# A change to a kernel

A Trainium2 kernel in raw Bass. Each change is traced through the code before it is run; then its result is given, and at the end why.

## The inputs

From the reference program:

~~~python
D_MODEL = 1024
BATCH = 1
SEQ = 512
DEPTH = 2
DEC_BATCH = 8
DEC_SEQ = 4
PAST_LEN = 1024
PAGE_SIZE = 128
N_RET_LAYERS = DEPTH // 2
N_ATTN_LAYERS = DEPTH - N_RET_LAYERS
RET_HEADS = 4
RET_DK = D_MODEL // RET_HEADS
RET_DV = 2 * D_MODEL // RET_HEADS
RET_CHUNK = 128
N_HEADS = 16
N_KV_HEADS = 4
HEAD_DIM = 64
GROUP = N_HEADS // N_KV_HEADS
WINDOW = 128
D_FF = ((8 * D_MODEL // 3 + 255) // 256) * 256
ROPE_THETA = 10000.0
EPS = 1e-6
NEG_INF = -1e30
kernel_name = "yoco_retention_swa_sink_decoder_step"
_drawn_inputs = setup_inputs
def setup_inputs(seed: int = 0) -> dict:
    key = jax.random.key(seed)
    ks = jax.random.split(key, 20)
    f32 = jnp.float32
    res = (2.0 * DEPTH) ** -0.5
    w_cache = min(WINDOW, PAST_LEN)
    nrm = lambda k, shape, s: jax.random.normal(k, shape, f32) * s
    return {
        "x_prompt": nrm(ks[0], (BATCH, SEQ, D_MODEL), 1.0),
        "x_sample": nrm(ks[1], (DEC_BATCH, DEC_SEQ, D_MODEL), 1.0),
        "state_ret": nrm(ks[2], (N_RET_LAYERS, DEC_BATCH, RET_HEADS, RET_DK, RET_DV), 0.1),
        "cache_k": nrm(ks[3], (DEC_BATCH, w_cache, N_KV_HEADS, HEAD_DIM), 1.0),
        "cache_v": nrm(ks[4], (DEC_BATCH, w_cache, N_KV_HEADS, HEAD_DIM), 1.0),
        "ln_ret": 1.0 + nrm(ks[5], (N_RET_LAYERS, D_MODEL), 0.02),
        "w_ret_in": nrm(ks[6], (N_RET_LAYERS, D_MODEL, 2 * RET_HEADS * RET_DK + 2 * RET_HEADS * RET_DV), D_MODEL ** -0.5),
        "w_ret_out": nrm(ks[7], (N_RET_LAYERS, RET_HEADS * RET_DV, D_MODEL), res * (RET_HEADS * RET_DV) ** -0.5),
        "ln_ffn": 1.0 + nrm(ks[8], (DEPTH, D_MODEL), 0.02),
        "w_ffn_in": nrm(ks[9], (DEPTH, D_MODEL, 2 * D_FF), D_MODEL ** -0.5),
        "w_ffn_out": nrm(ks[10], (DEPTH, D_FF, D_MODEL), res * D_FF ** -0.5),
        "ln_kv": 1.0 + nrm(ks[11], (D_MODEL,), 0.02),
        "w_kv": nrm(ks[12], (D_MODEL, 2 * N_KV_HEADS * HEAD_DIM), D_MODEL ** -0.5),
        "k_norm": 1.0 + nrm(ks[13], (HEAD_DIM,), 0.02),
        "ln_attn": 1.0 + nrm(ks[14], (N_ATTN_LAYERS, D_MODEL), 0.02),
        "w_q": nrm(ks[15], (N_ATTN_LAYERS, D_MODEL, N_HEADS * HEAD_DIM), D_MODEL ** -0.5),
        "q_norm": 1.0 + nrm(ks[16], (N_ATTN_LAYERS, HEAD_DIM), 0.02),
        "sinks": nrm(ks[17], (N_ATTN_LAYERS, N_HEADS), 0.5),
        "w_o": nrm(ks[18], (N_ATTN_LAYERS, N_HEADS * HEAD_DIM, D_MODEL), res * (N_HEADS * HEAD_DIM) ** -0.5),
    }
def setup_inputs(seed=0):
    import zlib
    import numpy as np
    out = dict(_drawn_inputs(seed))
    spreads = {}
    factors = {'ln_ffn': 5.123,
     'ln_kv': 7.949,
     'k_norm': 7.92,
     'ln_attn': 31.042,
     'q_norm': 26.661,
     'sinks': 200.0}
    for name, (base, spread) in spreads.items():
        noise = np.random.default_rng([zlib.crc32(name.encode()), seed]).standard_normal(out[name].shape)
        drawn = base * np.exp(spread * noise) if base else spread * noise
        out[name] = jnp.asarray(drawn.astype(out[name].dtype))
    for name, factor in factors.items():
        out[name] = (out[name] * factor).astype(out[name].dtype)
    return out
~~~

## The kernel

This version passes the check below. Parts that the changes do not touch are left out, as marked.

~~~python
from contextlib import ExitStack
import numpy as np
import concourse.bass as bass
from concourse import mybir
F32 = mybir.dt.float32
F32R = mybir.dt.float32r
ACT = mybir.ActivationFunctionType
ALU = mybir.AluOpType
AX = mybir.AxisListType
P = 128
D = 1024
KT = D // P
B, TD = 8, 4
NS_TOK = B * TD
SEQ = 512
NCH = SEQ // P
T = NS_TOK + SEQ
HT = T // 2
RH, DK, DV = 4, 256, 512
FF = 2816
NH, NKV, HD = 16, 4, 64
# ... lines 22 to 26 left out
RET_BLOCKS = 16
RET_FIRST = 4
N_FFN0 = RH * RET_BLOCKS
FFN_BLOCKS = sum(2 * p + KT for p in ROUNDS)
N_ATT = N_FFN0 + FFN_BLOCKS
# ... lines 32 to 34 left out
C_REP4 = 512
# ... lines 36 to 39 left out
C_EPS = C_BMASK + 8
C_SEL = C_EPS + 1
C_TS = C_SEL + 4 * 32
C_MASK = C_TS + 4 * 32
NC_FIX = C_MASK + 256
G_RET, G_FFN0, G_FFN1, G_KV, G_ATT, G_KN, G_QN = 0, 8, 16, 24, 32, 40, 41
G_SINK = 42
G_SINKS = G_SINK + NH
NG = G_SINKS + NKV
# ... lines 49 to 59 left out
A_QT, A_KTT, A_VT, A_COSA, A_SINA = 0, 4352, 5440, 6720, 7264
A_KCT, A_VCACHE, A_NRM, A_SMASK = 7808, 9856, 11904, 14080
A_KC = (11904, 12928)
A_S, A_PT = (11904, 12960), 6720
A_PS, A_PPT = (7808, 8832, 11904), (12960, 9856)
# ... lines 65 to 67 left out
S_AT = ((1, 0), (4, 0), (5, 0), (4, 384))
# ... lines 69 to 76 left out
class Index:
    def __init__(self, c, *terms):
        self.c, self.terms = c, terms
    def __add__(self, n):
        return Index(self.c + n, *self.terms)
    def loop(self, stride, i):
        return Index(self.c, *self.terms, (stride, i))
    def half(self):
        return Index(self.c // 2, *[(s // 2, i) for s, i in self.terms])
    def times(self, m):
        return Index(self.c * m, *[(s * m, i) for s, i in self.terms])
    @property
    def v(self):
        out = self.c
        for s, i in self.terms:
            out = i * s + out
        return out
class Chain:
    def __init__(self, eng, sem):
        self.eng, self.sem, self.at = eng, sem, Index(0)
        self.k = 0
    def link(self, ins):
        ins.then_inc(self.sem, 1)
        self.k += 1
        self.eng.wait_ge(self.sem, (self.at + self.k).v)
# ... lines 102 to 110 left out
BIAS = 4
OUT_BIAS = 2
def build(nc, A):
    with ExitStack() as ctx:
        sb = lambda n, s, d=F32: ctx.enter_context(nc.sbuf_tensor(n, s, d))
        sem = lambda n: ctx.enter_context(nc.semaphore(n))
        x = sb("x", [P, KT, T])
        xg_hi, xg_lo = sb("xg_hi", [P, KT, T], F32R), sb("xg_lo", [P, KT, T], F32R)
        pr_hi, pr_lo = sb("pr_hi", [P, KT, T], F32R), sb("pr_lo", [P, KT, T], F32R)
        w_raw = sb("w_raw", [P, 2, BLK])
        w_hi, w_lo = sb("w_hi", [P, 4, BLK], F32R), sb("w_lo", [P, 4, BLK], F32R)
        rstd, sqsum, sq = sb("rstd", [P, T]), sb("sqsum", [P, T]), sb("sq", [P, T])
        rstd_tok = sb("rstd_tok", [P, 8])
        cst, gain = sb("cst", [P, NC_FIX]), sb("gain", [P, NG])
        arena = sb("arena", [P, ARENA])
        s_hi, s_lo = sb("s_hi", [P, 2, DV], F32R), sb("s_lo", [P, 2, DV], F32R)
        v_stack = sb("v_stack", [P, DV], F32R)
# ... lines 128 to 133 stand in the diff
        w_hi_done, w_lo_done, blocks = sem("w_hi_done"), sem("w_lo_done"), sem("blocks")
        gain_in, cst_in, table_in = sem("gain_in"), sem("cst_in"), sem("table_in")
        xg_hi_done, xg_lo_done = sem("xg_hi_done"), sem("xg_lo_done")
        pg_hi_done, pg_lo_done = sem("pg_hi_done"), sem("pg_lo_done")
        x_done, sumsq_done = sem("x_done"), sem("sumsq_done")
        stat_mm, stat_sqrt, rstd_done = sem("stat_mm"), sem("stat_sqrt"), sem("rstd_done")
        gp_chain, v_chain, a_chain = sem("gp_chain"), sem("v_chain"), sem("a_chain")
        x_in, x_squared, dec_in = [sem(f"x_in{k}") for k in range(KT // 2)], sem("x_squared"), sem("dec_in")
        v_sum, v_evac, v_centred = sem("v_sum"), sem("v_evac"), sem("v_centred")
        qk_evac, gate_evac, out_evac = sem("qk_evac"), sem("gate_evac"), sem("out_evac")
        krep_done, ktr_done, scores_done = sem("krep_done"), sem("ktr_done"), sem("scores_done")
        ktok_done, masked_done, pstate_mm, pstate_evac = sem("ktok_done"), sem("masked_done"), sem("pstate_mm"), sem("pstate_evac")
        inner_done, o_evac = sem("inner_done"), sem("o_evac")
        khi_done, kmask_done, vrep_mm, vhi_done, vlo_done = sem("khi_done"), sem("kmask_done"), sem("vrep_mm"), sem("vhi_done"), sem("vlo_done")
        qhi_done, qlo_done, qm_zero = sem("qhi_done"), sem("qlo_done"), sem("qm_zero")
        s_in, s_hi_done, s_lo_done = [sem(f"s_in{s}") for s in range(S_SLOTS)], sem("s_hi_done"), sem("s_lo_done")
        pst_out = sem("pst_out")
        state_read, upd_done, s_new, s_out = sem("state_read"), sem("upd_done"), sem("s_new"), [sem(f"s_out{s}") for s in range(S_SLOTS)]
        cross_evac, so_done, gate_pre, gate_act, gate_kept = sem("cross_evac"), sem("so_done"), sem("gate_pre"), sem("gate_act"), sem("gate_kept")
        so_centred, so_sqrt, so_normed, so_turned = sem("so_centred"), sem("so_sqrt"), sem("so_normed"), sem("so_turned")
        so_mixed, so_hi, so_lo = sem("so_mixed"), sem("so_hi"), sem("so_lo")
        osq_done, osqsum_done = sem("osq_done"), sem("osqsum_done")
        var_mm, var_sqrt, mixed, mixed_hi, mixed_lo = sem("var_mm"), sem("var_sqrt"), sem("mixed"), sem("mixed_hi"), sem("mixed_lo")
# ... lines 157 to 162 stand in the diff
        kout_mm, kout_done, copies, y_out, caches_out = sem("kout_mm"), sem("kout_done"), sem("copies"), sem("y_out"), sem("caches_out")
        def ar(off, *shape):
            n = int(np.prod(shape))
            v = arena[:, off:off + n]
            if len(shape) == 2:
                v = v.rearrange("p (a b) -> p a b", a=shape[0])
            if len(shape) == 3:
                v = v.rearrange("p (a b c) -> p a b c", a=shape[0], b=shape[1])
            return v
        two = lambda ap: ap.rearrange("p (s t) -> p s t", s=2)
        pair = lambda c: ps[:, 2 * c:2 * c + 2, 0:HT]
        ident, ones, ones64, rot = (cst[:, o:o + P] for o in (C_IDENT, C_ONES, C_ONES64, C_ROT))
        eps = cst[:, C_EPS:C_EPS + 1]
        g_col = lambda o, k: gain[:, o + k:o + k + 1]
        tok = lambda t: slice(0, P) if t == 0 else slice(NS_TOK + P * (t - 1), NS_TOK + P * t)
# ... lines 178 to 180 left out
        v_cen = ar(A_VC, NCH, DV)
        k_tok = ar(A_KTOK, NCH, DK)
# ... lines 183 to 185 left out
        pst = ar(A_TMP, 2, DV)
        cross = arena[0:64, A_CROSS:A_CROSS + DV]
        so_tok = arena[0:32, A_CROSS:A_CROSS + DV]
        tmp = ar(A_TMP, 2, T)
        osum = ar(A_TMP, 2, SEQ)
        dec = arena[:, A_DEC:A_DEC + SEQ]
        sel_h = arena[0:64, A_SEL:A_SEL + 32]
        gate_s, o_s = ar(A_GATE_S, 4, NS_TOK), ar(A_O_S, 4, NS_TOK)
        v_sums = small[:, 0:8]
        so_sum, so_var = small[0:32, 8:9], small[0:32, 9:10]
        k_rep = ar(A_TMP, 2, P)
        k_st = arena[:, A_TMP + 256:A_TMP + 512]
# ... lines 198 to 203 stand in the diff
            def weights(n):
                if n.terms or n.c >= 2:
                    sp.wait_ge(w_lo_done, (n + (-1)).v)
                src = A["w"][bass.ds(n.v, 1)].rearrange("a p n -> (a p) n") if n.terms else A["w"][n.c]
                sp.dma_start(w_raw[:, n.c % 2, :], src).then_inc(w_in[n.c % 2], 16)
            def state(one, h, b):
                if one.terms or one.c or b >= S_SLOTS:
                    sp.wait_ge(s_out[b % S_SLOTS], (one.times(B // S_SLOTS) + b // S_SLOTS).times(16).v)
                src = A["state"][b][bass.ds(h, 1)].rearrange("a (t p) e -> (a p) t e", p=P)
                sp.dma_start(s_buf[:, b % S_SLOTS, :, :], src).then_inc(s_in[b % S_SLOTS], 16)
            def head(one, h, last_head):
                n = one.times(RET_BLOCKS) + RET_FIRST
# ... lines 216 to 239 left out
            n0 = N_FFN0 + 2
# ... lines 241 to 243 left out
        def split_hi(act, n):
            act.wait_ge(w_in[n.c % 2], (n.half() + 1).times(16).v)
            act.wait_ge(blocks, (n + 1).v)
# ... lines 247 to 251 left out
        def product(pe, bank_pair, w_of, n_k, mov, tail=None, halves=(0, 1)):
            hi, lo = mov
            for k in range(n_k):
                if tail is not None:
                    tail(k)
                for w, xs in ((0, (hi, lo)), (1, (hi,))):
                    for xi, xm in enumerate(xs):
                        for s in halves:
                            last = pe.matmul(ps[:, 2 * bank_pair + s, 0:HT], w_of(w, k), xm[:, k, s * HT:(s + 1) * HT],
                                             start=(k == 0 and w == 0 and xi == 0), stop=(k == n_k - 1 and w == 1))
            return last
        def w_tile(n):
            return lambda w, k: (w_hi, w_lo)[w][:, n.c % 4, k * P:(k + 1) * P]
# ... lines 265 to 273 left out
        def stats_mm(pe, r, tok_major):
            pe.wait_ge(sumsq_done, r + 1)
# ... lines 276 to 281 left out
        def stats_act(act, r, tok_major):
# ... lines 283 to 285 left out
            if tok_major:
                nc.scalar.activation(rstd_tok[:, 0:5], ps[:, 6, 300:305], ACT.Sqrt, bias=eps, scale=1.0 / D).then_inc(stat_sqrt, 1)
            else:
                act.sem_inc(stat_sqrt, 1)
            nc.scalar.activation(two(rstd[:, :]), pair(3), ACT.Sqrt, bias=eps, scale=1.0 / D).then_inc(stat_sqrt, 1)
        def stats_dve(dve, r, tok_major):
            dve.wait_ge(stat_sqrt, 2 * r + 2)
            if tok_major:
                nc.vector.reciprocal(rstd_tok[:, 0:5], rstd_tok[:, 0:5]).then_inc(rstd_done, 1)
            else:
                dve.sem_inc(rstd_done, 1)
            nc.vector.reciprocal(rstd[:, :], rstd[:, :]).then_inc(rstd_done, 1)
            dve.wait_ge(rstd_done, 2 * r + 2)
        @block.gpsimd
        def _(gp):
            gp.wait_ge(x_in[2], 16)
            gp.dma_start(cst[:, :], A["cst"]).then_inc(cst_in, 16)
            gp.dma_start(arena[:, A_COS:A_COS + 2 * T], A["rope_ret"]).then_inc(table_in, 16)
            gp.dma_start(dec, A["dec"][0]).then_inc(dec_in, 16)
            nc.gpsimd.memset(q_masked.bitcast(F32), 0.0).then_inc(qm_zero, 1)
            count = [0]
            def sumsq(r, k, ready, val):
                gp.wait_ge(ready, val)
                if k == 0:
                    if r:
                        gp.wait_ge(stat_mm, r)
                    last = nc.gpsimd.tensor_tensor(sqsum[:, :], x[:, k, :], x[:, k, :], ALU.mult)
                else:
                    nc.gpsimd.tensor_tensor(sq[:, :], x[:, k, :], x[:, k, :], ALU.mult).then_inc(gp_chain, 1)
                    count[0] += 1
                    gp.wait_ge(gp_chain, count[0])
                    last = nc.gpsimd.tensor_tensor(sqsum[:, :], sqsum[:, :], sq[:, :], ALU.add)
                if k == KT - 1:
                    last.then_inc(sumsq_done, 1)
                else:
                    last.then_inc(gp_chain, 1)
                    count[0] += 1
                    gp.wait_ge(gp_chain, count[0])
            for h in range(RH):
                if h + 1 < RH:
                    gp.wait_ge(masked_done, h + 1)
                    gp.dma_start(dec, A["dec"][h + 1]).then_inc(dec_in, 16)
                gp.wait_ge(pstate_evac, h + 1)
                gp.dma_start(A["st_p"][0, h].rearrange("(t p) e -> p t e", p=P), pst).then_inc(pst_out, 16)
                for b in range(B):
                    gp.wait_ge(s_new, B * h + b + 1)
                    gp.dma_start(A["st_s"][b, h].rearrange("(t p) e -> p t e", p=P), s_buf[:, b % S_SLOTS, :, :])\
                        .then_inc(s_out[b % S_SLOTS], 16)
                if h == 0:
                    for name, out in (("cache_k", "ck_s"), ("cache_v", "cv_s")):
                        gp.dma_start(A[out][:, 0:WIN - TD, :], A[name][:, TD:WIN, :]).then_inc(copies, 16)
            for k in range(KT):
                sumsq(1, k, out_evac, 4 * (RH - 1) + OUT_BIAS + k // 2 + 1)
            gp.wait_ge(so_lo, RH)
            gp.wait_ge(pst_out, 16 * RH)
            for s in range(S_SLOTS):
                gp.wait_ge(s_out[s], 16 * RH * B // S_SLOTS)
            gp.dma_start(arena[:, A_COSA:A_COSA + 2 * T], A["rope_att"]).then_inc(table_in, 16)
            gp.dma_start(arena[:, A_SMASK:A_SMASK + 1056], A["smask"]).then_inc(table_in, 16)
            gp.dma_start(ar(A_VCACHE, B, 256), A["cache_v"].rearrange("b w f -> w b f")).then_inc(kc_in, 16)
            for half in range(2):
                gp.dma_start(ar(A_KC[half], 4, 256), A["cache_k"][4 * half:4 * half + 4].rearrange("b w f -> w b f")).then_inc(kc_in, 16)
            for k in range(KT):
# ... lines 349 to 355 stand in the diff
            v_att = ar(A_VT, 5, 256)
            gp.dma_start(A["cv_p"], v_att[:, 4, :]).then_inc(caches_out, 16)
            for b in range(B):
                gp.dma_start(A["cv_s"][b, WIN - TD:WIN, :], v_att[TD * b:TD * b + TD, 0, :]).then_inc(caches_out, 16)
            gp.wait_ge(kout_done, 2)
            k_out = sqsum[:, 0:512].rearrange("p (a b) -> p a b", a=2)
            gp.dma_start(A["ck_p"], k_out[:, 0, :]).then_inc(caches_out, 16)
            for b in range(B):
                gp.dma_start(A["ck_s"][b, WIN - TD:WIN, :], k_out[TD * b:TD * b + TD, 1, :]).then_inc(caches_out, 16)
            gp.wait_ge(caches_out, 16 * (2 + 2 * B))
            for k in range(KT):
                sumsq(3, k, x_done, KT + k + 1)
            for k in range(KT):
                gp.wait_ge(x_done, 2 * KT + k + 1)
                gp.dma_start(A["y"][:, k, :], x[:, k, :]).then_inc(y_out, 16)
            gp.wait_ge(y_out, 16 * KT)
            gp.wait_ge(copies, 32)
            gp.wait_ge(pst_out, 16 * RH)
            for s in range(S_SLOTS):
                gp.wait_ge(s_out[s], 16 * RH * B // S_SLOTS)
        @block.scalar
        def _(act):
            ch = Chain(act, a_chain)
            def gained_hi(k, off, dst, done):
                nc.scalar.activation(dst[:, k, :], x[:, k, :], ACT.Copy, scale=g_col(off, k)).then_inc(done, 1)
            act.dma_start(gain[:, :], A["gain"]).then_inc(gain_in, 16)
# ... lines 382 to 385 left out
            for k in range(KT):
                act.wait_ge(x_in[k // 2], 16)
                gained_hi(k, G_RET, xg_hi, xg_hi_done)
                nc.scalar.activation(ar(A_Q, KT, T)[:, k, :], x[:, k, :], ACT.Square).then_inc(x_squared, 1)
# ... lines 390 to 393 left out
            def qk(h, n, tail):
# ... lines 395 to 399 left out
                for d in range(2):
                    qv = q_masked[:, d * QMW:(d + 1) * QMW].rearrange("p (b c) -> p b c", c=132)
                    last = nc.scalar.activation(qv[:, :, 0:TD], q_t[:, d, 0:NS_TOK].rearrange("p (b t) -> p b t", t=TD), ACT.Copy)
                last.then_inc(qhi_done, 1)
                for d in range(2):
                    last = nc.scalar.activation(k_rep[:, d, :].rearrange("p (r t) -> p r t", r=4),
                                                k_t[:, d, 0:NS_TOK].unsqueeze(1).broadcast_to([P, 4, NS_TOK]), ACT.Copy)
                last.then_inc(krep_done, 1)
            def head(one, last_head):
# ... lines 409 to 414 left out
                for t in range(5):
                    if t < 4:
                        act.wait_ge(v_sum, (one.times(4) + (t + 1)).v)
                    else:
                        act.wait_ge(blocks, (n + (4 + BIAS)).v)
# ... lines 420 to 436 left out
                act.sem_inc(o_evac, 1)
                nc.scalar.activation(osq, o_t, ACT.Square).then_inc(osq_done, 1)
                for g in range(4):
                    state_hi(2 * g + 1)
                    if g == 1:
                        act.wait_ge(var_mm, (one + 1).v)
                        nc.scalar.activation(osum[:, 0, :], ps[:, VAR_BANK, :], ACT.Sqrt, bias=eps, scale=1.0 / DV).then_inc(var_sqrt, 1)
# ... lines 444 to 450 left out
                nc.scalar.activation(gate_s, gate_t[:, :, 0:NS_TOK], ACT.Copy).then_inc(gate_kept, 1)
# ... lines 452 to 454 left out
                def tail(c):
                    if c == 0:
                        act.wait_ge(mixed, (one + 1).v)
                        nc.scalar.activation(pr_hi[:, 0:4, NS_TOK:T], o_t, ACT.Copy).then_inc(mixed_hi, 1)
                    if c == 1:
                        act.wait_ge(so_centred, (one + 1).v)
                        ch.link(nc.scalar.activation(ps[0:32, SO_BANK, :], so_tok, ACT.Square, accum_out=so_var))
                        nc.scalar.activation(so_var, so_var, ACT.Sqrt, bias=eps[0:32, :], scale=1.0 / DV).then_inc(so_sqrt, 1)
                    if c == 2:
                        act.wait_ge(so_mixed, (one + 1).v)
                        nc.scalar.activation(pr_hi[:, 0:4, 0:NS_TOK], o_s, ACT.Copy).then_inc(so_hi, 1)
# ... lines 466 to 520 left out
            ffn(N_FFN0, 1, 0)
            act.wait_ge(blocks, N_ATT + BIAS)
            for k in range(KT):
                gained_hi(k, G_ATT, pr_hi, pg_hi_done)
            for c in range(2):
                split_hi(act, Index(N_ATT + 2 + c))
# ... lines 527 to 531 left out
            for c in range(2, 4):
                split_hi(act, Index(N_ATT + 2 + c))
            nrm, kt, qt = ar(A_NRM, 4, T), ar(A_KTT, 2, T), ar(A_QT, KT, T)
            tile = lambda i: kt[:, i, :] if i < 2 else qt[:, i - 2, :]
            def squares(i):
                act.wait_ge(q_raw, i + 1)
                if i >= 2:
                    act.wait_ge(nrm_mm, i - 1)
                else:
                    act.wait_ge(kct_mm, 2)
                nc.scalar.activation(nrm[:, 2 + i % 2, :], tile(i), ACT.Square).then_inc(nrm_sq, 1)
            def norm_sqrt(i):
                act.wait_ge(nrm_mm, i + 1)
# ... lines 545 to 564 stand in the diff
            st_ = small
            def exps_s(g):
                S = ar(A_S[g % 2], 1056)
                act.wait_ge(att_max, g + 1)
                neg = st_[:, 52 + g % 2:53 + g % 2]
                nc.scalar.activation(st_[:, 56 + g % 2:57 + g % 2], gain[:, G_SINKS + g:G_SINKS + g + 1], ACT.Exp, bias=neg)
                nc.scalar.activation(S, S, ACT.Exp, bias=neg, accum_out=st_[:, 54 + g % 2:55 + g % 2]).then_inc(att_exp, 1)
            exps_s(0)
            exps_s(1)
            for g in range(NKV):
                u, lo_p = g // 2, 64 * (g % 2)
                act.wait_ge(att_tr, g + 1)
                if g:
# ... lines 578 to 580 left out
                if g + 2 < NKV:
                    exps_s(g + 2)
                act.wait_ge(att_pv, g + 1)
                nc.scalar.activation(xg_hi[lo_p:lo_p + 64, 4 * u:4 * u + 4, 0:NS_TOK],
                                     ps[lo_p:lo_p + 64, 6 + g % 2, 0:P].rearrange("p (j t) -> p j t", j=4), ACT.Copy).then_inc(att_hi, 1)
            def exps(n):
                c, g = units[n]
                w0 = P if c == 0 else 0
                e = 4 * (n % 4)
                S = ar(A_PS[n % 3], 4, 256)
                act.wait_ge(att_max, NKV + n + 1)
                for j in range(4):
                    nc.scalar.activation(st_[:, 32 + e + j:33 + e + j], gain[:, G_SINK + 4 * g + j:G_SINK + 4 * g + j + 1], ACT.Exp,
                                         bias=st_[:, e + j:e + j + 1])
                for j in range(4):
                    last = nc.scalar.activation(S[:, j, w0:256], S[:, j, w0:256], ACT.Exp, bias=st_[:, e + j:e + j + 1],
                                                accum_out=st_[:, 16 + e + j:17 + e + j])
                last.then_inc(att_exp, 1)
            def probs_t(n):
                k0 = 1 if units[n][0] == 0 else 0
                act.wait_ge(att_tr, NKV + n + 1)
                if n >= 2:
                    act.wait_ge(att_pv, NKV + n - 1)
                nc.scalar.activation(ar(A_PPT[n % 2], 2, 512)[:, k0:2, :], ps[:, 4 + k0:6, :], ACT.Copy).then_inc(att_pt, 1)
            def outs(n):
                c, g = units[n]
                u, lo_p = g // 2, 64 * (g % 2)
                act.wait_ge(att_pv, NKV + n + 1)
                nc.scalar.activation(xg_hi[lo_p:lo_p + 64, 4 * u:4 * u + 4, tok(c + 1)],
# ... lines 610 to 623 left out
        def _(pe):
            pe.sem_inc(blocks, BIAS)
            pe.sem_inc(state_read, 1)
            xg, pr = (xg_hi, xg_lo), (pr_hi, pr_lo)
            def qk(h, n, before, beside):
                for c in range(4):
# ... lines 630 to 633 left out
                    product(pe, QK_PAIRS[c], w_tile(Index(c)), KT, xg, lambda k: beside(c, k)).then_inc(blocks, 1)
            def head(one, last_head):
# ... lines 636 to 638 left out
                for kb in range(4):
# ... lines 640 to 647 left out
                    last.then_inc(blocks, 1)
# ... lines 649 to 656 left out
                    if kb == 1:
                        pe.wait_ge(ktok_done, (one + 1).v)
                        for J in range(NCH):
                            bank, col = S_AT[J]
# ... lines 661 to 667 left out
                pe.matmul(ps[:, VREP_BANK, :], cst[0:32, C_REP4:C_REP4 + P], v_tok(0)[0:32, :], start=True, stop=True).then_inc(vrep_mm, 1)
# ... lines 669 to 752 left out
                for g in range(4):
# ... lines 754 to 758 left out
                    out_tiles(g, (0,) if last_head and g < 2 else (0, 1)).then_inc(blocks, 1)
# ... lines 760 to 769 left out
            def gemm(n, pos, n_k, mov, tail=None):
                pe.wait_ge(w_lo_done, (n + 1).v)
                pe.wait_ge(evac, (n + (1 - N_FFN0)).v)
                product(pe, pos, w_tile(n), n_k, mov, tail).then_inc(blocks, 1)
            def ffn(n0, r_stats, layer):
                mov, hid = (xg, pr) if layer == 0 else (pr, xg)
                pairs = sum(ROUNDS) * layer
                for r, np_ in enumerate(ROUNDS):
                    first = 1 if r == 0 else 0
                    if first:
                        for c in range(4):
# ... lines 781 to 783 left out
                            if c == 2:
                                pe.wait_ge(evac, n0 - N_FFN0 + BIAS)
# ... lines 786 to 801 left out
            ffn(N_FFN0, 1, 0)
            for c in range(2):
# ... lines 804 to 806 left out
                gemm(Index(N_ATT + c), c, KT, xg, tail)
                if c == 0:
                    pe.wait_ge(evac, N_ATT - N_FFN0 + BIAS - 1)
# ... lines 810 to 817 left out
            pe.wait_ge(evac, N_ATT - N_FFN0 + BIAS)
            stats_mm(pe, 2, True)
            pe.wait_ge(kct_done, 2)
            pe.wait_ge(w_lo_done, N_ATT + 4)
            for t in range(5):
                if t == 4:
                    pe.wait_ge(stat_sqrt, 6)
                last = token_product(pe, 4 + t // 2, (t % 2) * 256, t, (2, 3), 4, 256, xg, 0, KT)
            last.then_inc(blocks, 2)
            nrm, kt, qt, v_att = ar(A_NRM, 4, T), ar(A_KTT, 2, T), ar(A_QT, KT, T), ar(A_VT, 5, 256)
            tile = lambda i: kt[:, i, :] if i < 2 else qt[:, i - 2, :]
            def head_sums(i):
                pe.wait_ge(nrm_sq, i + 1)
                if i:
                    pe.wait_ge(nrm_sqrt, i)
                for s in range(2):
# ... lines 834 to 845 stand in the diff
                if j == 0:
# ... lines 847 to 860 stand in the diff
                pe.transpose(ps[:, 3, u * P:u * P + P], kt[:, u, tok(4)], ident)
            for u in range(2):
                last = pe.transpose(ps[0:32, 4, u * P:u * P + P], kt[:, u, 0:NS_TOK], ident)
            last.then_inc(kout_mm, 1)
            kct, vc = ar(A_KCT, 2, B * P), ar(A_VCACHE, B, 256)
            qs_keep = sq[:, 0:256].rearrange("p (u c) -> p u c", u=2)
            pe.wait_ge(qsr_done, 1)
            def scores_s(g):
                u, rows = g // 2, slice(64 * (g % 2), 64 * (g % 2) + 64)
                if g:
                    pe.wait_ge(att_masked, g)
                for i in range(2):
                    pe.matmul(ps[:, i, :], qs_keep[rows, u, :], kct[rows, u, i * 512:i * 512 + 512], start=True, stop=True)
                pe.matmul(ps[:, 2, 0:32], qs_keep[rows, u, :], kt[rows, u, 0:NS_TOK], start=True, stop=True).then_inc(att_s, 1)
            scores_s(0)
            scores_s(1)
            for g in range(NKV):
# ... lines 878 to 883 left out
                S = ar(A_S[g % 2], 1056)
                for i in range(B):
                    pe.transpose(ps[:, 3 + i // 4, (i % 4) * P:(i % 4) * P + P], S[:, i * P:i * P + P], ident)
                pe.transpose(ps[0:32, 5, 0:P], S[:, 1024:1056], ident).then_inc(att_tr, 1)
                if g + 2 < NKV:
# ... lines 889 to 893 left out
                for i in range(B):
                    pe.matmul(ps[rows, 6 + g % 2, 0:P], vc[:, i, g * HD:g * HD + HD], pt[:, i, :], start=(i == 0), stop=False)
                pe.matmul(ps[rows, 6 + g % 2, 0:P], v_att[0:32, 0, g * HD:g * HD + HD], pt_new[:, :], start=False, stop=True).then_inc(att_pv, 1)
            def scores(n):
                c, g = units[n]
                u, rows = g // 2, slice(64 * (g % 2), 64 * (g % 2) + 64)
                w0 = P if c == 0 else 0
                pe.wait_ge(att_masked, NKV + max(n - 1, 0))
                for j in range(4):
                    last = pe.matmul(ps[:, 2 * (n % 2) + j // 2, (j % 2) * 256 + w0:(j % 2) * 256 + 256], qt[rows, 4 * u + j, tok(c + 1)],
                                     kt[rows, u, NS_TOK + P * (c - 1) + w0:NS_TOK + P * (c + 1)], start=True, stop=True)
                last.then_inc(att_s, 1)
            def turned(n):
                k0 = 1 if units[n][0] == 0 else 0
                S = ar(A_PS[n % 3], 4, 256)
                pe.wait_ge(att_p, NKV + n + 1)
                pe.wait_ge(att_pt, NKV + n)
# ... lines 911 to 914 left out
            def values(n):
# ... lines 916 to 918 left out
                pe.wait_ge(att_pt, NKV + n + 1)
                pe.wait_ge(att_lo, NKV + n - 1)
# ... lines 921 to 931 left out
            pe.wait_ge(att_lo, NKV + len(units))
# ... lines 933 to 936 left out
        def _(dve):
            V = nc.vector
            ch = Chain(dve, v_chain)
            tt = lambda out, a, b, op: V.tensor_tensor(out, a, b, op)
            dve.sem_inc(evac, BIAS)
            dve.sem_inc(out_evac, OUT_BIAS)
            def gained_lo(k, off, hi, lo, hi_done, at, done):
                dve.wait_ge(hi_done, at)
                V.scalar_tensor_tensor(out=lo[:, k, :], in0=x[:, k, :], scalar=g_col(off, k), in1=hi[:, k, :].bitcast(F32),
                                       op0=ALU.mult, op1=ALU.subtract).then_inc(done, 1)
# ... lines 947 to 955 left out
            tt(sqsum[:, :], xsq[:, 0, :], xsq[:, 1, :], ALU.add).then_inc(sumsq_done, 1)
            cos_r, sin_r = ar(A_COS, T), ar(A_SIN_T, T)
            def qk(h, n, tail):
                for c in range(4):
# ... lines 960 to 964 left out
                    dve.wait_ge(blocks, (n + (c + 1 + BIAS)).v)
# ... lines 966 to 983 left out
            def head(one, h, last_head):
# ... lines 985 to 1001 left out
                for J in range(NCH):
                    bank, col = S_AT[J]
# ... lines 1004 to 1103 left out
            def ffn(n0, r_stats, layer):
                out_hi, out_lo = (pr_hi, pr_lo) if layer == 0 else (xg_hi, xg_lo)
                pairs = sum(ROUNDS) * layer
                for r, np_ in enumerate(ROUNDS):
                    def turn(n, q, m):
                        for p2 in range(2):
# ... lines 1110 to 1114 left out
                            dve.wait_ge(blocks, (n + (2 * p2 + 1 + BIAS)).v)
                            tt(two(a_t), pair(2 * p2), two(rstd[:, :]), ALU.mult).then_inc(ta_done, 1)
                            dve.wait_ge(ta_done, (q + p2 + 1).v)
                            dve.sem_inc(evac, 1)
                            dve.wait_ge(blocks, (n + (2 * p2 + 2 + BIAS)).v)
                            tt(two(b_t), pair(2 * p2 + 1), two(rstd[:, :]), ALU.mult).then_inc(evac, 1)
                            dve.wait_ge(evac, (n + (2 * p2 + 2 + BIAS - N_FFN0)).v)
                            dve.wait_ge(silu_done, (q + p2 + 1).v)
                            tt(b_t, b_t, a_t, ALU.mult).then_inc(hid_done, 1)
# ... lines 1124 to 1133 left out
                    if r < 2:
                        with dve.Fori(0, 2) as i:
                            for c in range(4):
                                split_lo(dve, Index(n0 + 2 + c).loop(4, i))
                                dve.wait_ge(blocks, Index(n0 + c + 1 + BIAS).loop(4, i).v)
                                xm = x[:, bass.ds(i * 4 + c, 1), :].rearrange("p a (s t) -> p (a s) t", s=2)
                                tt(xm, xm, pair(c), ALU.add).then_inc(evac, 1)
# ... lines 1141 to 1148 left out
            def x_add(n, m, at):
                dve.wait_ge(blocks, n + 1 + BIAS)
                tt(two(x[:, m, :]), two(x[:, m, :]), pair(m % 4), ALU.add).then_inc(x_done, 1)
                dve.wait_ge(x_done, at + 1)
                dve.sem_inc(evac, 1)
            ffn(N_FFN0, 1, 0)
            for k in range(KT):
                gained_lo(k, G_ATT, pr_hi, pr_lo, pg_hi_done, k + 1, pg_lo_done)
            for c in range(2):
                split_lo(dve, Index(N_ATT + 2 + c))
            stats_dve(dve, 2, True)
            nrm, kt, qt, v_att = ar(A_NRM, 4, T), ar(A_KTT, 2, T), ar(A_QT, KT, T), ar(A_VT, 5, 256)
            cos_a, sin_a = ar(A_COSA, T), ar(A_SINA, T)
            tile = lambda i: kt[:, i, :] if i < 2 else qt[:, i - 2, :]
            def raw(i, n, pos):
                dve.wait_ge(blocks, n + 1 + BIAS)
                tt(two(tile(i)), pair(pos), two(rstd[:, :]), ALU.mult).then_inc(evac, 1)
                dve.wait_ge(evac, n - N_FFN0 + 1 + BIAS)
                dve.sem_inc(q_raw, 1)
            def normed(i):
                dve.wait_ge(nrm_sqrt, i + 1)
                ch.link(V.reciprocal(nrm[:, i % 2, :], nrm[:, i % 2, :]))
                gk = gain[:, G_KN:G_KN + 1] if i < 2 else gain[:, G_QN:G_QN + 1]
                V.scalar_tensor_tensor(out=tile(i), in0=tile(i), scalar=gk, in1=nrm[:, i % 2, :], op0=ALU.mult, op1=ALU.mult).then_inc(nrm_y, 1)
            def roped(i):
                dve.wait_ge(rot_mm, i + 1)
                t0 = nrm[:, i % 2, :]
                ch.link(tt(two(t0), pair(3), two(sin_a), ALU.mult))
                dve.wait_ge(cos_done, i + 1)
                tt(tile(i), tile(i), t0, ALU.add).then_inc(rope_done, 1)
                dve.wait_ge(rope_done, i + 1)
            raw(0, N_ATT, 0)
            raw(1, N_ATT + 1, 1)
            for c in range(2, 4):
                split_lo(dve, Index(N_ATT + 2 + c))
            dve.wait_ge(blocks, N_ATT + 4 + BIAS)
            for t in range(5):
                last = V.tensor_scalar(v_att[:, t, :], ps[:, 4 + t // 2, (t % 2) * 256:(t % 2) * 256 + 256], rstd_tok[:, t:t + 1], None, ALU.mult)
            last.then_inc(va_done, 1)
# ... lines 1188 to 1211 stand in the diff
                ch.link(tt(mx, mx, gain[:, G_SINKS + g:G_SINKS + g + 1], ALU.max))
                V.tensor_scalar(st_[:, 52 + g % 2:53 + g % 2], mx, -1.0, None, ALU.mult).then_inc(att_max, 1)
            maxima_s(0)
            maxima_s(1)
            for g in range(NKV):
                u, lo_p = g // 2, 64 * (g % 2)
                S, den = ar(A_S[g % 2], 1056), st_[:, 54 + g % 2:55 + g % 2]
                dve.wait_ge(att_exp, g + 1)
                ch.link(tt(den, den, st_[:, 56 + g % 2:57 + g % 2], ALU.add))
                ch.link(V.reciprocal(den, den))
                V.tensor_scalar(S, S, den, None, ALU.mult).then_inc(att_p, 1)
                if g + 2 < NKV:
                    maxima_s(g + 2)
                dve.wait_ge(att_hi, g + 1)
                tt(xg_lo[lo_p:lo_p + 64, 4 * u:4 * u + 4, 0:NS_TOK], ps[lo_p:lo_p + 64, 6 + g % 2, 0:P].rearrange("p (j t) -> p j t", j=4),
                   xg_hi[lo_p:lo_p + 64, 4 * u:4 * u + 4, 0:NS_TOK].bitcast(F32), ALU.subtract).then_inc(att_lo, 1)
            def maxima(n):
                c, g = units[n]
                w0 = P if c == 0 else 0
                e = 4 * (n % 4)
# ... lines 1232 to 1240 stand in the diff
                V.tensor_scalar(st_[:, e:e + 4], mx, -1.0, None, ALU.mult).then_inc(att_max, 1)
            def probs(n):
                w0 = P if units[n][0] == 0 else 0
                e = 4 * (n % 4)
                S, den = ar(A_PS[n % 3], 4, 256), st_[:, 16 + e:20 + e]
                dve.wait_ge(att_exp, NKV + n + 1)
                ch.link(tt(den, den, st_[:, 32 + e:36 + e], ALU.add))
                ch.link(V.reciprocal(den, den))
                tt(S[:, :, w0:256], S[:, :, w0:256], den.unsqueeze(2).broadcast_to([P, 4, 256 - w0]), ALU.mult).then_inc(att_p, 1)
            def att_rest(n):
                c, g = units[n]
                u, lo_p = g // 2, 64 * (g % 2)
                dve.wait_ge(att_hi, NKV + n + 1)
                tt(xg_lo[lo_p:lo_p + 64, 4 * u:4 * u + 4, tok(c + 1)], ps[lo_p:lo_p + 64, 6 + n % 2, :].rearrange("p (j t) -> p j t", j=4),
                   xg_hi[lo_p:lo_p + 64, 4 * u:4 * u + 4, tok(c + 1)].bitcast(F32), ALU.subtract).then_inc(att_lo, 1)
# ... lines 1256 to 1263 left out
            for m in range(KT):
                split_lo(dve, Index(N_ATT + 12 + 2 + m))
                x_add(N_ATT + 12 + m, m, KT + m)
                gained_lo(m, G_FFN1, pr_hi, pr_lo, pg_hi_done, KT + m + 1, pg_lo_done)
            ffn(N_FFN1, 3, 1)
def _tables():
# ... lines 1270 to 1286 left out
    c[0:32, C_REP4:C_REP4 + P] = (p[0:32, None] == p[None, :] % 32)
    for h in range(RH):
        for J in range(NCH):
# ... lines 1290 to 1367 left out
        np.repeat(sink.reshape(NKV, GROUP).T, NS_TOK, axis=0),
# ... lines 1369 to 1383 left out
~~~

## The check

Each version is built for the chip and then run in the instruction-level simulator with its race detector on. The run must end, and the outputs must be finite and agree with the reference within bounds. A version can fail by a data race, a semaphore race, a deadlock, NaN or inf, wrong values, a read of memory that it has not written, or a refusal by the build. The simulator fills memory that was never written with NaN and refuses most reads of bytes that still belong to an earlier tile. The race detector takes semaphore waits and drains, with what follows from them, as order. Queue order serves between TensorE's matmuls and transposes, except in the row-tile case below; on another engine it does not order a compute instruction's write after an earlier compute instruction's read, whatever the distance. It also counts as data races, when nothing orders them, two engines on one PSUM bank and 32-partition quadrant, reads included; two matmuls from different row tiles of one tiling mode into one bank and quadrant; and two Pool instructions in which different Q7 cores both read or both write the same 16 partitions, the cores being counted from each operand's start partition. A wait on an engine's compute instruction covers its earlier compute instructions. Most reads of SBUF or PSUM bytes last written under another tensor's name are refused, padding included.

## Change 1, to the kernel above

~~~diff
--- before.py
+++ after.py
@@ -128,6 +128,7 @@
         k_stack = sb("k_stack", [P, DK], F32R)
         k_masked = pr_hi[:, 4:8, :].rearrange("p k t -> p (k t)")[:, 0:B * DK].rearrange("p (b d) -> p b d", b=B)
         q_masked = pr_lo[:, 4:8, :].rearrange("p k t -> p (k t)")[:, 0:2 * QMW]
+        q_fac = sb("q_fac", [P, 80])
         small, pt_new = sb("small", [P, 64]), sb("pt_new", [32, P])
         ps = ctx.enter_context(nc.psum_tensor("ps", [P, 8, 512], F32))
         w_in = [sem("w_in0"), sem("w_in1")]
@@ -157,6 +158,7 @@
         evac = sem("evac")
         ta_done, silu_done, hid_done, hid_hi, hid_lo = sem("ta_done"), sem("silu_done"), sem("hid_done"), sem("hid_hi"), sem("hid_lo")
         nrm_sq, nrm_mm, nrm_sqrt, nrm_y, rot_mm, rope_done = sem("nrm_sq"), sem("nrm_mm"), sem("nrm_sqrt"), sem("nrm_y"), sem("rot_mm"), sem("rope_done")
+        q_sq, q_sums, q_means, q_root, kv_raw = sem("q_sq"), sem("q_sums"), sem("q_means"), sem("q_root"), sem("kv_raw")
         q_raw, va_done, kc_in, kct_mm, kct_done, qsr_done = sem("q_raw"), sem("va_done"), sem("kc_in"), sem("kct_mm"), sem("kct_done"), sem("qsr_done")
         att_s, att_max, att_exp, att_p, att_tr, att_pt, att_pv = sem("att_s"), sem("att_max"), sem("att_exp"), sem("att_p"), sem("att_tr"), sem("att_pt"), sem("att_pv")
         cos_done, att_hi, att_lo, att_masked = sem("cos_done"), sem("att_hi"), sem("att_lo"), sem("att_masked")
@@ -198,6 +200,12 @@
         ofs_st = (0, 512, 896, 1152)
         st = lambda J: arena[:, A_ST + ofs_st[J]:A_ST + ofs_st[J] + SEQ - P * J]
         units = [(c, g) for c in range(NCH) for g in range(NKV)]
+        ROT_MID = {2: 0, 3: 2, 4: 4, 5: 6, 6: 7, 7: 8}
+        ROT_END = {2: 1, 3: 3, 4: 5}
+        QS_BANK, QS_COL = 4, 300
+        NQ = 2 * KT * NCH
+        rstd_s = q_fac[:, 72:73]
+        q_sq_s = sq[:, 256:512].rearrange("p (u c) -> p u c", u=2)
         block = ctx.enter_context(nc.Block())
         @block.sync
         def _(sp):
@@ -349,7 +357,6 @@
                 sumsq(2, k, x_done, k + 1)
             kt, qt = ar(A_KTT, 2, T), ar(A_QT, KT, T)
             for i in range(10):
-                gp.wait_ge(nrm_y, i + 1)
                 gp.wait_ge(rot_mm, i + 1)
                 tile = kt[:, i, :] if i < 2 else qt[:, i - 2, :]
                 nc.gpsimd.tensor_tensor(tile, tile, arena[:, A_COSA:A_COSA + T], ALU.mult).then_inc(cos_done, 1)
@@ -545,20 +552,30 @@
                 if i >= 2:
                     act.wait_ge(rope_done, i - 1)
                 nc.scalar.activation(two(nrm[:, i % 2, :]), pair(2), ACT.Sqrt, bias=eps, scale=1.0 / HD).then_inc(nrm_sqrt, 1)
+            def q_squares(j):
+                act.wait_ge(q_raw, 2 + j + 1)
+                if j >= 2:
+                    act.wait_ge(q_sums, j - 1)
+                else:
+                    act.wait_ge(nrm_mm, j + 1)
+                nc.scalar.activation(q_sq_s[:, j // 4, (j % 4) * NS_TOK:(j % 4 + 1) * NS_TOK], ps[:, 2 * (j % 2), 0:NS_TOK], ACT.Square)
+                nc.scalar.activation(two(nrm[:, 2 + j % 2, :]), pair(j % 2), ACT.Square).then_inc(q_sq, 1)
             squares(0)
             squares(1)
             for j in range(KT):
                 split_hi(act, Index(N_ATT + 4 + 2 + j))
-                norm_sqrt(j)
-                squares(j + 2)
-            norm_sqrt(8)
-            norm_sqrt(9)
+                if j < 2:
+                    norm_sqrt(j)
+                if j == 0:
+                    act.wait_ge(sumsq_done, 3)
+                q_squares(j)
+            act.wait_ge(q_means, 1)
+            nc.scalar.activation(q_fac[:, 0:NQ + NKV], q_fac[:, 0:NQ + NKV], ACT.Sqrt, bias=eps, scale=1.0 / HD).then_inc(q_root, 1)
             k_out = sqsum[:, 0:512].rearrange("p (a b) -> p a b", a=2)
             act.wait_ge(kout_mm, 1)
             nc.scalar.activation(k_out[:, 0, :], ps[:, 3, 0:256], ACT.Copy).then_inc(kout_done, 1)
             nc.scalar.activation(k_out[0:32, 1, :], ps[0:32, 4, 0:256], ACT.Copy).then_inc(kout_done, 1)
             qs_keep = sq[:, 0:256].rearrange("p (u c) -> p u c", u=2)
-            act.wait_ge(sumsq_done, 3)
             for u in range(2):
                 last = nc.scalar.activation(qs_keep[:, u, :].rearrange("p (j t) -> p j t", j=4), qt[:, 4 * u:4 * u + 4, 0:NS_TOK], ACT.Copy)
             last.then_inc(qsr_done, 1)
@@ -834,12 +851,23 @@
                     last = pe.matmul(ps[:, 4 + s, 0:HT], ones64, nrm[:, 2 + i % 2, s * HT:(s + 1) * HT], start=True, stop=True)
                 last.then_inc(nrm_mm, 1)
             def rotate(i):
-                pe.wait_ge(nrm_y, i + 1)
+                pe.wait_ge(nrm_y if i < 2 else q_raw, i + 1)
                 if i:
                     pe.wait_ge(rope_done, i)
                 for s in range(2):
                     last = pe.matmul(ps[:, 6 + s, 0:HT], rot, tile(i)[:, s * HT:(s + 1) * HT], start=True, stop=True)
                 last.then_inc(rot_mm, 1)
+            def q_square_sums(j):
+                pe.wait_ge(q_sq, j + 1)
+                for c in range(NCH):
+                    col = QS_COL + 2 * (c * KT + j)
+                    last = pe.matmul(ps[:, QS_BANK, col:col + 2], nrm[:, 2 + j % 2, tok(c + 1)], ones64[:, 63:65], start=True, stop=True)
+                last.then_inc(q_sums, 1)
+            def beside_q(j, k):
+                if k == 2 and j:
+                    q_square_sums(j - 1)
+                if k == KT // 2 and j in ROT_MID:
+                    rotate(ROT_MID[j])
             pe.wait_ge(va_done, 1)
             for j in range(KT):
                 n = N_ATT + 4 + j
@@ -847,14 +875,18 @@
                     pe.wait_ge(pg_lo_done, KT)
                 pe.wait_ge(w_lo_done, n + 1)
                 pe.wait_ge(evac, n - 2 + BIAS - N_FFN0 + 1)
-                product(pe, j % 2, w_tile(Index(n)), KT, pr).then_inc(blocks, 1)
-                head_sums(j)
-                if j:
-                    rotate(j - 1)
-            head_sums(8)
-            rotate(7)
-            head_sums(9)
-            rotate(8)
+                if j >= 2:
+                    pe.wait_ge(q_sq, j - 1)
+                product(pe, j % 2, w_tile(Index(n)), KT, pr, lambda k: beside_q(j, k)).then_inc(blocks, 1)
+                if j < 2:
+                    head_sums(j)
+                if j in ROT_END:
+                    rotate(ROT_END[j])
+            q_square_sums(KT - 1)
+            for u in range(2):
+                pe.matmul(ps[:, QS_BANK, QS_COL + NQ + 2 * u:QS_COL + NQ + 2 * u + 2], q_sq_s[:, u, :], ones64[:, 63:65], start=True, stop=True)
+            pe.matmul(ps[:, QS_BANK, QS_COL + NQ + NKV:QS_COL + NQ + NKV + 1], cst[0:32, C_REP4:C_REP4 + P], rstd_tok[0:32, 0:1],
+                      start=True, stop=True).then_inc(q_sums, 1)
             rotate(9)
             pe.wait_ge(rope_done, 10)
             for u in range(2):
@@ -1188,24 +1220,46 @@
             dve.wait_ge(va_done, 1)
             dve.sem_inc(evac, 2)
             dve.wait_ge(table_in, 48)
+            def raw_q(j):
+                n = N_ATT + 4 + j
+                dve.wait_ge(blocks, n + 1 + BIAS)
+                V.tensor_scalar(two(qt[:, j, :]), pair(j % 2), gain[:, G_QN:G_QN + 1], None, ALU.mult).then_inc(evac, 1)
+                dve.wait_ge(evac, n - N_FFN0 + 1 + BIAS)
+                dve.sem_inc(q_raw, 1)
             for j in range(KT):
                 split_lo(dve, Index(N_ATT + 4 + 2 + j))
-                raw(2 + j, N_ATT + 4 + j, j % 2)
-                normed(j)
-                if j:
-                    roped(j - 1)
-            normed(8)
-            roped(7)
-            normed(9)
-            roped(8)
+                if j in ROT_MID:
+                    roped(ROT_MID[j])
+                raw_q(j)
+                if j < 2:
+                    normed(j)
+                if j in ROT_END:
+                    roped(ROT_END[j])
+            ch.link(tt(q_fac[:, 74:79], rstd_tok[:, 0:5], rstd_tok[:, 0:5], ALU.mult))
+            dve.wait_ge(q_sums, KT + 1)
+            V.tensor_copy(rstd_s, ps[:, QS_BANK, QS_COL + NQ + NKV:QS_COL + NQ + NKV + 1])
+            for c in range(NCH):
+                V.tensor_scalar(q_fac[:, 2 * KT * c:2 * KT * (c + 1)], ps[:, QS_BANK, QS_COL + 2 * KT * c:QS_COL + 2 * KT * (c + 1)],
+                                q_fac[:, 75 + c:76 + c], None, ALU.mult)
+            ch.link(V.tensor_copy(q_fac[:, NQ:NQ + NKV], ps[:, QS_BANK, QS_COL + NQ:QS_COL + NQ + NKV]))
+            ch.link(V.tensor_scalar(q_fac[:, NQ:NQ + NKV], q_fac[:, NQ:NQ + NKV], rstd_s, None, ALU.mult))
+            V.tensor_scalar(q_fac[:, NQ:NQ + NKV], q_fac[:, NQ:NQ + NKV], rstd_s, None, ALU.mult).then_inc(q_means, 1)
             roped(9)
+            ch.link(V.tensor_scalar(q_fac[:, 74:79], rstd_tok[:, 0:5], HD ** -0.5, None, ALU.mult))
+            ch.link(V.tensor_scalar(rstd_s, rstd_s, HD ** -0.5, None, ALU.mult))
+            dve.wait_ge(q_root, 1)
+            ch.link(V.reciprocal(q_fac[:, 0:NQ + NKV], q_fac[:, 0:NQ + NKV]))
+            for c in range(NCH):
+                V.tensor_scalar(q_fac[:, 2 * KT * c:2 * KT * (c + 1)], q_fac[:, 2 * KT * c:2 * KT * (c + 1)], q_fac[:, 75 + c:76 + c], None, ALU.mult)
+            ch.link(V.tensor_scalar(q_fac[:, NQ:NQ + NKV], q_fac[:, NQ:NQ + NKV], rstd_s, None, ALU.mult))
             st_, smask = small, ar(A_SMASK, 1056)
             def maxima_s(g):
                 S, mx = ar(A_S[g % 2], 1056), st_[:, 58:59]
                 dve.wait_ge(att_s, g + 1)
                 if g >= 2:
                     dve.wait_ge(att_tr, g - 1)
-                V.scalar_tensor_tensor(out=S, in0=ps[:, 0:3, :].rearrange("p b c -> p (b c)")[:, 0:1056], scalar=HD ** -0.5, in1=smask,
+                V.scalar_tensor_tensor(out=S, in0=ps[:, 0:3, :].rearrange("p b c -> p (b c)")[:, 0:1056],
+                                       scalar=q_fac[:, NQ + g:NQ + g + 1], in1=smask,
                                        op0=ALU.mult, op1=ALU.add).then_inc(att_masked, 1)
                 dve.wait_ge(att_masked, g + 1)
                 ch.link(V.tensor_reduce(mx, S, AX.X, ALU.max))
@@ -1232,9 +1286,12 @@
                 S, mx = ar(A_PS[n % 3], 4, 256), st_[:, 48:52]
                 dve.wait_ge(att_s, NKV + n + 1)
                 dve.wait_ge(att_tr, NKV + max(n - 2, 0))
-                mask = cst[:, C_MASK + w0:C_MASK + 256].unsqueeze(1).broadcast_to([P, 4, 256 - w0])
                 src = ps[:, 2 * (n % 2):2 * (n % 2) + 2, :].rearrange("p b (j c) -> p (b j) c", j=2)[:, :, w0:256]
-                V.scalar_tensor_tensor(out=S[:, :, w0:256], in0=src, scalar=HD ** -0.5, in1=mask, op0=ALU.mult, op1=ALU.add).then_inc(att_masked, 1)
+                for j in range(4):
+                    f = 2 * KT * c + 2 * (4 * (g // 2) + j) + g % 2
+                    last = V.scalar_tensor_tensor(out=S[:, j, w0:256], in0=src[:, j, :], scalar=q_fac[:, f:f + 1], in1=cst[:, C_MASK + w0:C_MASK + 256],
+                                                  op0=ALU.mult, op1=ALU.add)
+                last.then_inc(att_masked, 1)
                 dve.wait_ge(att_masked, NKV + n + 1)
                 ch.link(V.tensor_reduce(mx, S[:, :, w0:256], AX.X, ALU.max))
                 ch.link(tt(mx, mx, gain[:, G_SINK + 4 * g:G_SINK + 4 * g + 4], ALU.max))
~~~

### Trace

1. Hunks in order.
- New SBUF tensor `q_fac` [P,80] (320 bytes per partition).
- New semaphores `q_sq, q_sums, q_means, q_root, kv_raw`.
- New tables `ROT_MID`, `ROT_END`; bank 4 column 300; `NQ` = 64; `rstd_s` = column 72; `q_sq_s` = `sq[:, 256:512]`.
- Pool: the cosine loop drops its `nrm_y` wait.
- Scalar: `q_squares` squares PSUM pairs 0/1 into `nrm[:, 2..3]` and `q_sq_s`; only tiles 0 and 1 keep `norm_sqrt`; one Sqrt runs on `q_fac`; the `sumsq_done` wait moves earlier.
- PE: `rotate` waits `q_raw` for i >= 2; `q_square_sums` writes bank 4; rotations move into or behind products; three closing matmuls.
- Vector: `raw_q` replaces `raw`, and `normed` stays for j < 2; factors are built in `q_fac`; the scores take `q_fac` scalars.

2. Space. `q_fac` adds 320 bytes. ARENA and BLK are in lines left out, so the total cannot be formed. Each column used (0:68, 72, 74:79) lies inside 80. The printed lines show no refusal, but this stays a residual risk.

3. Does the algebra hold? The old query was psum·rstd·gain/sqrt(mean((psum·rstd)²)+eps). Now `raw_q` stores psum·gain; rotation is linear and the factor is one number per token and head, so it may follow the score matmul. `q_fac` first holds S·rstd², then sqrt(S·rstd²/64+eps), then its reciprocal, then that times rstd·`HD ** -0.5`. The old constant 1/8 is thereby contained. The algebra matches.

4. Are the columns right? `ones64[:, 63:65]` takes the last column of the lower 64-block and the first of the upper, giving two head sums per tile. For c=0, j=0 the column is 300; for c=2, j=3 it is 300+2·19 = 338; for c=3, j=7 it is 362:364. Vector reads 300+16c, 16 wide, multiplied by `q_fac[:, 75+c]`, the square of `rstd_tok[:, c+1]`, which is `tok(c+1)`. The reader's `f` = 16c+2(4u+j)+g%2 is the same index. Sample columns are 364:366 and 366:368, the replicated rstd 368; `NQ + g` = 64+2u+g%2. Rows of `q_sq_s` run (j t), as do those of `qs_keep`, and `C_REP4` repeats row p%32. The indices agree.

5. Can Scalar read a pair while another engine uses it? `raw_q(j)` increments `evac`, waits it, then increments `q_raw` to j+3; `q_squares(j)` waits `2 + j + 1`. So Vector's read precedes Scalar's. The next writer is product j+2, with `pe.wait_ge(q_sq, j - 1)`: at its index 2 the value is 1, at 7 it is 6, meaning `q_squares(5)` is done. The `evac` wait covers Vector. Both sides are ordered.

6. Is the `nrm[:, 2 + j % 2]` slot free? For j=0,1 `nrm_mm` >= 1, 2 means `head_sums(0)`, `(1)` have read it. For j=2, `q_sums` >= 1 means `q_square_sums(0)` has read slot 2; for j=7, `q_sums` >= 6 covers sums 5. `q_sq_s` is written only after `act.wait_ge(sumsq_done, 3)` at j=0, past Pool's use of `sq` in round 2. That same earlier wait also serves the later `qs_keep` copy on this engine, so its removal there leaves no gap.

7. Bank 4 collisions? `norm_sqrt(0)` reads banks 4,5 on Scalar. `q_square_sums(0)` runs in product 1 at k=2 after `q_sq` >= 1, issued on Scalar behind `norm_sqrt(0)`; a wait covers earlier instructions. Sum 1, in product 2, waits `q_sq` 2, behind `norm_sqrt(1)`. `head_sums(1)` writes columns 0:272, waits `nrm_sqrt` 1, and starts fresh. Its `start` clears bits in the bank; the Trainium skill's PSUM page says bits go and data stays, and every sum at 300 and up is a single matmul that accumulates nothing. The products accumulate in banks 0–3, and rotations write 6 and 7, so the interleaving clears no open group. The K=32 matmul uses one row tile only, against full-array K=128 ones.

8. Does bank 4 get overwritten by the key transposes while Vector reads the sums? Vector's PSUM reads wait `q_sums, KT + 1` = 9 (eight plus one closing increment) and stand before `roped(9)`. PE transposes after `rope_done` 10, a later Vector instruction, covering those reads. Between them only `rotate(9)` writes, to banks 6,7. Bank 3's last readers are covered by `q_raw` 10 and `q_sq` 8.

9. Deadlock trace. j=0: product 0; `head_sums(0)`; Scalar `norm_sqrt(0)` then `q_squares(0)`; Vector `raw_q(0)`, `normed(0)`. j=1: product 1 needs `q_sq` 1 at k=2, available; `head_sums(1)` then frees `norm_sqrt(1)` and `normed(1)`. j=2: k=2 needs `q_sq` 2; k=4 `rotate(0)` needs `nrm_y` 1; Vector does `roped(0)` before `raw_q(2)`, and `roped(1)` after; PE does `rotate(1)` after product 2 with `rope_done` 1. Scalar's `split_hi` at j=2 needs only product 0. j=4: mid 4 needs `q_raw` 5 (`raw_q(2)`), end 5 needs 6. j=7: mid 8 needs `q_raw` 9 (`raw_q(6)`) and `rope_done` 8 from j=6. Tail: sums 7, `rotate(9)` with `rope_done` 9. Vector waits `q_sums` 9, raises `q_means`, finishes `roped(9)`, only then waits `q_root`; Scalar needs `q_means` alone. Rotation order is 0 to 9 on both engines. No cycle.

10. Does Pool lose an order? `rot_mm` i+1 follows PE's wait on `nrm_y` or `q_raw`, so the tile is written and PE's read done before the cosine multiply. Vector's sum waits `cos_done`. No other engine reads the tile in between.

11. `t0 = nrm[:, i % 2]`: `roped(0)` overwrites what `normed(0)` read; `rot_mm` 1 follows `nrm_y` 1, and tile 1 is alike. `roped(2)` follows the `rope_done` 1 wait. Later `A_S` overlays `nrm`; maxima wait `att_s`, which PE raises after its last read.

12. Vector's own chain. The `rstd_s` copy and four scalings are unlinked, but the linked copy to `NQ` waits a later increment, covering them. The last in-place scaling reads `rstd_s`; overwriting it and 74:79 comes after `roped(9)`, whose link and `rope_done` wait cover it. After `q_root`, reciprocal is linked, the four scalings are disjoint, and the final link covers all before the scores. Columns 0:68 are written before the Sqrt reads them. `rstd_tok` was ready before `va_done`, which PE waited.

13. Operands: each score instruction has one PSUM tensor, one SBUF tensor and a [P,1] SBUF scalar; legal under the Trainium skill's PSUM rules. `maxima` loops j over four slices, covering the former block, and increments `att_masked` once on the last.

14. Semaphores: each new one has a single incrementing engine, and `kv_raw` is unused. `q_raw` stays Vector-only, two plus eight increments, matching `rotate(9)`'s 10.

15. Weighing: no fault was found on the printed lines. The riskiest new access is Scalar's read of the query pair beside PE's reuse; `pe.wait_ge(q_sq, j - 1)` closes it. Residual doubt lies in SBUF room and the left-out lines. The forecast is a pass.

Verdict before the run: it passes the check (chance of passing: 87 in 100).

### Result

The version passed the check.

## Why change 1 passed

A near version failed with a data race:

~~~text
PsumBankConflict: PSUM bank conflict (core 0): Activation READ(ps) and the earlier DVE READ(ps) both use PSUM bank 0, partitions 0-31, and nothing orders them: the earlier instruction is DVE instruction #609 and engine Activation is only synchronized with DVE instructions through #607.
[cut]
~~~

From that version to this one:

~~~diff
--- before.py
+++ after.py
@@ -554,5 +554,5 @@
                 nc.scalar.activation(two(nrm[:, i % 2, :]), pair(2), ACT.Sqrt, bias=eps, scale=1.0 / HD).then_inc(nrm_sqrt, 1)
             def q_squares(j):
-                act.wait_ge(blocks, N_ATT + 4 + j + 1 + BIAS)
+                act.wait_ge(q_raw, 2 + j + 1)
                 if j >= 2:
                     act.wait_ge(q_sums, j - 1)
@@ -852,5 +852,5 @@
                 last.then_inc(nrm_mm, 1)
             def rotate(i):
-                pe.wait_ge(nrm_y, i + 1)
+                pe.wait_ge(nrm_y if i < 2 else q_raw, i + 1)
                 if i:
                     pe.wait_ge(rope_done, i)
@@ -1226,5 +1226,5 @@
                 V.tensor_scalar(two(qt[:, j, :]), pair(j % 2), gain[:, G_QN:G_QN + 1], None, ALU.mult).then_inc(evac, 1)
                 dve.wait_ge(evac, n - N_FFN0 + 1 + BIAS)
-                dve.sem_inc(nrm_y, 1)
+                dve.sem_inc(q_raw, 1)
             for j in range(KT):
                 split_lo(dve, Index(N_ATT + 4 + 2 + j))
~~~

The change gives each query product pair two readers: Vector's `raw_q` scales `pair(j % 2)` into `qt`, and Scalar's `q_squares` squares the same banks. The Trainium skill's PSUM page counts two engines on one bank and 32-partition quadrant as a collision, reads included, and the check says the same.

`act.wait_ge(q_raw, 2 + j + 1)` keeps them apart. `raw` for tiles 0 and 1 gives two increments. Each `raw_q(j)` then waits for its own `evac` value before `dve.sem_inc(q_raw, 1)`, so `q_raw` at `j + 3` means that Vector's read of that pair has completed.

The near version waited for `blocks`, which shows only that PE finished the product. It released Vector and Scalar together. Its message reports an Activation read and a DVE read in bank 0, with Activation synchronized through #607 while the DVE read is #609. Bank 0 lies in pair 0, so the DVE read is likely `raw_q` for an even `j` and the Activation read is likely in `q_squares`. The increment moved from `nrm_y` to `q_raw` is what lets the new wait be met.

On the write side, `pe.wait_ge(q_sq, j - 1)` and the `evac` wait hold product `j + 2` until both readers finish.

On a chip. No chip run of this version is shown, and a pass in the simulator leaves that open.

The trace in hindsight. The forecast was right. Step 5 decided it: `raw_q(j)` raises `q_raw` to j+3 after its `evac` wait, and `q_squares(j)` waits for that value. Recounting gives 3 at j=0 and 10 at j=7, as steps 5 and 14 have it. Step 15 named the PE reuse of the pair as riskiest; the near run shows the reader against reader pair, closed in step 5, is the one that failed. The build settles step 2's open doubt about SBUF room, which rested on left-out sizes, and the run settles the left-out lines for this check.

To carry over. When a change adds a second engine reading a PSUM bank and 32-partition quadrant that another engine also reads, check that one reader waits for the other's completed read, because a wait on the matmul alone releases both at once.
